# A change to a kernel

A Trainium2 kernel in Tile. Each change is traced through the code before it is run; then its result is given, and at the end why.

## The inputs

From the reference program:

~~~python
D_MODEL = 2048
BATCH = 1
SEQ = 256
DEPTH = 2
MEM_LEN = 256
N_HEADS = 12
MIX_WIDTH = 3 * D_MODEL // 4
HEAD_DIM = MIX_WIDTH // N_HEADS
DIFF_QK_DIM = HEAD_DIM // 2
N_KV_HEADS = 4
GQA_GROUP = N_HEADS // N_KV_HEADS
KV_WIDTH = N_KV_HEADS * HEAD_DIM
WINDOW = 128
BLOCK = 128
N_MEM_HEADS = 4
MEM_WIDTH = D_MODEL - MIX_WIDTH
MEM_HEAD_DIM = MEM_WIDTH // N_MEM_HEADS
D_FF = 4 * D_MODEL
N_BUCKETS = 32
MAX_DISTANCE = 128
RMS_EPS = 1e-6
NEG_INF = -1e30
N_LAYERS_A = (DEPTH + 1) // 2
N_LAYERS_B = DEPTH // 2
IN_A = 3 * MIX_WIDTH + MEM_WIDTH
IN_B = MIX_WIDTH + 2 * KV_WIDTH + MEM_WIDTH
kernel_name = "hybrid_diffattn_swa_sink_memxattn_encoder"
_drawn_inputs = setup_inputs
def setup_inputs(seed: int = 0) -> dict:
    key = jax.random.key(seed)
    ks = jax.random.split(key, 26)
    f32 = jnp.float32
    def w(k, shape, fan_in):
        return jax.random.normal(k, shape, f32) * fan_in ** -0.5
    def gain(k, shape):
        return 1.0 + 0.05 * jax.random.normal(k, shape, f32)
    x = jax.random.normal(ks[0], (BATCH, SEQ, D_MODEL), f32)
    mem = jax.random.normal(ks[1], (BATCH, MEM_LEN, D_MODEL), f32)
    offset = jax.random.randint(ks[2], (BATCH, 1), 0, 1024, dtype=jnp.int32)
    positions = offset + jnp.arange(SEQ, dtype=jnp.int32)[None, :]
    return {
        "x": x,
        "mem": mem,
        "positions": positions,
        "rel_bias": 0.5 * jax.random.normal(ks[3], (N_BUCKETS, N_HEADS), f32),
        "norm_attn": gain(ks[4], (DEPTH, D_MODEL)),
        "norm_mem": gain(ks[5], (DEPTH, D_MODEL)),
        "norm_mlp": gain(ks[6], (DEPTH, D_MODEL)),
        "w_in_a": w(ks[7], (N_LAYERS_A, D_MODEL, IN_A), D_MODEL),
        "a_q_norm": gain(ks[8], (N_LAYERS_A, DIFF_QK_DIM)),
        "a_k_norm": gain(ks[9], (N_LAYERS_A, DIFF_QK_DIM)),
        "a_lambda_q1": 0.1 * jax.random.normal(ks[10], (N_LAYERS_A, DIFF_QK_DIM), f32),
        "a_lambda_k1": 0.1 * jax.random.normal(ks[11], (N_LAYERS_A, DIFF_QK_DIM), f32),
        "a_lambda_q2": 0.1 * jax.random.normal(ks[12], (N_LAYERS_A, DIFF_QK_DIM), f32),
        "a_lambda_k2": 0.1 * jax.random.normal(ks[13], (N_LAYERS_A, DIFF_QK_DIM), f32),
        "a_subln": gain(ks[14], (N_LAYERS_A, HEAD_DIM)),
        "w_in_b": w(ks[15], (N_LAYERS_B, D_MODEL, IN_B), D_MODEL),
        "b_q_norm": gain(ks[16], (N_LAYERS_B, HEAD_DIM)),
        "b_k_norm": gain(ks[17], (N_LAYERS_B, HEAD_DIM)),
        "b_sink": 0.5 * jax.random.normal(ks[18], (N_LAYERS_B, N_HEADS), f32),
        "w_mem_kv": w(ks[19], (DEPTH, D_MODEL, 2 * MEM_WIDTH), D_MODEL),
        "m_q_norm": gain(ks[20], (DEPTH, MEM_HEAD_DIM)),
        "m_k_norm": gain(ks[21], (DEPTH, MEM_HEAD_DIM)),
        "w_out": w(ks[22], (DEPTH, MIX_WIDTH + MEM_WIDTH, D_MODEL), MIX_WIDTH + MEM_WIDTH),
        "w_up": w(ks[23], (DEPTH, D_MODEL, D_FF), D_MODEL),
        "w_down": w(ks[24], (DEPTH, D_FF, D_MODEL), D_FF),
    }
def setup_inputs(seed=0):
    import zlib
    import numpy as np
    out = dict(_drawn_inputs(seed))
    spreads = {}
    factors = {'norm_mem': 8.0,
     'a_lambda_q1': 8.0,
     'b_q_norm': 8.0,
     'b_k_norm': 8.0,
     'b_sink': 8.0,
     'm_q_norm': 8.0,
     'm_k_norm': 8.0,
     'a_lambda_q2': 3.134}
    for name, (base, spread) in spreads.items():
        noise = np.random.default_rng([zlib.crc32(name.encode()), seed]).standard_normal(out[name].shape)
        drawn = base * np.exp(spread * noise) if base else spread * noise
        out[name] = __import__('jax').numpy.asarray(drawn.astype(out[name].dtype))
    for name, factor in factors.items():
        out[name] = (out[name] * factor).astype(out[name].dtype)
    return out
~~~

## The kernel

This version passes the check below.

~~~python
import math
from collections import deque
from contextlib import ExitStack
import numpy as np
import concourse.bacc as bacc
import concourse.bass as bass
import concourse.tile as tile
from concourse import mybir
from concourse._compat import with_exitstack
from concourse.bass_utils import run_bass_kernel_spmd
from concourse.masks import make_identity
F32 = mybir.dt.float32
F32R = mybir.dt.float32r
BF16 = mybir.dt.bfloat16
I32 = mybir.dt.int32
AF = mybir.ActivationFunctionType
ALU = mybir.AluOpType
AX = mybir.AxisListType
P = 128
S = 256
D = 2048
KT = D // P
FF = 4 * D
EPS = 1e-6
NEG = -1e30
LOWEST = -3.0e38
LAM_INIT = 0.8 - 0.6 * math.exp(-0.3 * 0)
G_ATTN, G_MEM, G_MLP = 0, 2 * KT, 4 * KT
G_AQ, G_AK, G_BQ, G_BK = 96, 97, 98, 99
G_MQ, G_MK, G_SUB = 100, 102, 104
NG = 105
R_SINK = 256
NR = 268
@with_exitstack
def trunk(ctx: ExitStack, tc: tile.TileContext, xin, memin, pos, rel, gcol, rows,
          w_a, w_b, w_mem, w_out, w_up, w_down, out):
    nc = tc.nc
    cp = ctx.enter_context(tc.tile_pool(name="cp", bufs=1))
    wp = ctx.enter_context(tc.tile_pool(name="wp", bufs=4))
    xp = ctx.enter_context(tc.tile_pool(name="xp", bufs=1))
    tp = ctx.enter_context(tc.tile_pool(name="tp", bufs=1))
    pp = ctx.enter_context(tc.tile_pool(name="pp", bufs=4, space=bass.MemoryType.PSUM))
    dp = ctx.enter_context(tc.tile_pool(name="dp", bufs=1, space=bass.MemoryType.DRAM))
    uid = [0]
    def nm(s):
        uid[0] += 1
        return f"{s}{uid[0]}"
    def bank(tag="aux"):
        return pp.tile([P, 512], F32, tag=tag, name=nm(tag))
    def half(tag):
        return xp.tile([P, 2, 256], F32R, tag=tag, name=nm(tag), bufs=16 if tag == "x2" else 12)
    def blk(shape, dt):
        return xp.tile(shape, dt, tag="blk", name=nm("blk"), bufs=10)
    def big(shape):
        return xp.tile(shape, F32, tag="big", name=nm("big"), bufs=1)
    def t2k(shape, dt=F32):
        return tp.tile(shape, dt, tag="t2k", name=nm("t2k"), bufs=6)
    def t1k():
        return tp.tile([P, 256], F32, tag="t1k", name=nm("t1k"), bufs=4)
    def small(n):
        return tp.tile([P, n], F32, tag="sm", name=nm("sm"), bufs=24)
    def as32(t):
        return t.bitcast(F32)
    gc = cp.tile([P, NG], F32, name="gc")
    nc.sync.dma_start(gc, gcol)
    xT = cp.tile([P, KT, S], F32, name="xT")
    nc.scalar.preload_act_table_set("natural_log_exp_and_others")
    ident = cp.tile([P, P], F32, name="ident")
    make_identity(nc, ident)
    ones = cp.tile([P, P], F32, name="ones")
    nc.vector.memset(ones, 1.0)
    acc = cp.tile([P, S], F32, name="acc")
    r2 = cp.tile([P, S], F32, name="r2")
    gs = cp.tile([P, 5], F32, name="gs")
    neglam = cp.tile([P, 1], F32, name="neglam")
    rw = cp.tile([P, NR], F32, name="rw")
    def inv_sqrt(dst, src, n):
        y = small(n)
        nc.scalar.activation(y, src, AF.Ln)
        nc.scalar.activation(y, y, AF.Exp, scale=-0.5)
        e = small(n)
        nc.vector.tensor_tensor(e, y, y, op=ALU.mult)
        nc.vector.scalar_tensor_tensor(e, e, -0.5, src, op0=ALU.mult, op1=ALU.mult)
        nc.vector.scalar_tensor_tensor(dst, e, 1.5, y, op0=ALU.add, op1=ALU.mult)
    pending = deque()
    def tick(n=1):
        for _ in range(n if len(pending) < 24 else 2):
            if pending:
                pending.popleft()()
    def idle():
        pass
    def flush():
        while pending:
            pending.popleft()()
    def piece(src, parts=1):
        raw = wp.tile([P, 1024], F32, tag="raw", name=nm("raw"))
        hi = wp.tile([P, 1024], F32R, tag="hi", name=nm("hi"))
        lo = wp.tile([P, 1024], F32R, tag="lo", name=nm("lo"))
        n = 1024 // parts
        for i in range(parts):
            c = slice(i * n, (i + 1) * n)
            nc.sync.dma_start(raw[:, c], src[:, c])
            nc.scalar.copy(hi[:, c], raw[:, c])
            nc.vector.tensor_tensor(lo[:, c], raw[:, c], as32(hi)[:, c], op=ALU.subtract)
        return hi, lo
    def split_gain(hi, lo, src, g):
        nc.scalar.activation(hi, src, AF.Copy, scale=g)
        nc.vector.scalar_tensor_tensor(lo, src, g, as32(hi), op0=ALU.mult, op1=ALU.subtract)
    def split(hi, lo, src):
        nc.scalar.copy(hi, src)
        nc.vector.tensor_tensor(lo, src, as32(hi), op=ALU.subtract)
    def split_tok(hi, lo, src, g):
        split_gain(hi, lo, src, g)
    def make_x2(src, g, tag="x2"):
        t = half(tag)
        split_gain(t[:, 0, :], t[:, 1, :], src, g)
        return t
    def add_sq(k, src):
        if k == 0:
            nc.scalar.activation(acc, src, AF.Square)
        else:
            sq = t1k()
            nc.scalar.activation(sq, src, AF.Square)
            nc.gpsimd.tensor_tensor(acc, acc, sq, op=ALU.add)
    def tok_stats(st):
        ps = bank()
        for t in range(2):
            nc.tensor.matmul(ps[:, t:t + 1], lhsT=acc[:, t * P:(t + 1) * P], rhs=ones[:, 0:1], start=True, stop=True)
        e1 = small(2)
        nc.vector.tensor_scalar(e1, ps[:, 0:2], 1.0 / D, EPS, op0=ALU.mult, op1=ALU.add)
        nc.vector.tensor_scalar_mul(st[:, 0:2], e1, EPS)
        inv_sqrt(st[:, 2:4], e1, 2)
    def mlp_stats():
        ps = bank()
        nc.tensor.matmul(ps[:, 0:S], lhsT=ones, rhs=acc, start=True, stop=True)
        e1 = t1k()
        nc.vector.tensor_scalar(e1, ps[:, 0:S], 1.0 / D, EPS, op0=ALU.mult, op1=ALU.add)
        nc.vector.reciprocal(r2, e1)
    def chunk_tok(w, c, X2, before=None, parts=1):
        ps = [bank("mm") for _ in range(2)]
        for j in range(8):
            if before is not None:
                before(j)
            hi, lo = piece(w[c, j], parts if j < 2 else 1)
            for t in range(2):
                for kk in range(2):
                    k = 2 * j + kk
                    ws = slice(kk * 512, kk * 512 + 512)
                    xh = X2[k][:, 0, t * P:(t + 1) * P]
                    xl = X2[k][:, 1, t * P:(t + 1) * P]
                    nc.tensor.matmul(ps[t], lhsT=xh, rhs=hi[:, ws], start=(k == 0), stop=False)
                    nc.tensor.matmul(ps[t], lhsT=xl, rhs=hi[:, ws], start=False, stop=False)
                    nc.tensor.matmul(ps[t], lhsT=xh, rhs=lo[:, ws], start=False, stop=(k == KT - 1))
            tick()
        return ps
    def chunk_out(w, c, nj, x2_of, tag, steps=1, hold=0):
        ps = [bank(tag) for _ in range(4)]
        def mms(o, k, ws, hi, lo, x2):
            flat = x2.rearrange("p a s -> p (a s)")
            if k == 0:
                nc.tensor.matmul(ps[o], lhsT=hi[:, ws], rhs=flat, start=True, stop=False)
            nc.tensor.matmul(ps[o][:, 256:512], lhsT=lo[:, ws], rhs=x2[:, 0, :], start=False, stop=False)
            if k > 0:
                nc.tensor.matmul(ps[o], lhsT=hi[:, ws], rhs=flat, start=False, stop=(k == 2 * nj - 1))
        held = []
        for j in range(nj):
            hi, lo = piece(w[c, j])
            x2 = [x2_of(2 * j), x2_of(2 * j + 1)]
            if j >= nj - hold:
                held.append((j, hi, lo, x2))
                continue
            for kk in range(2):
                for o in range(4):
                    mms(o, 2 * j + kk, slice(kk * 512 + o * P, kk * 512 + (o + 1) * P), hi, lo, x2[kk])
            tick(steps)
        for o in range(4 if held else 0):
            for j, hi, lo, x2 in held:
                for kk in range(2):
                    mms(o, 2 * j + kk, slice(kk * 512 + o * P, kk * 512 + (o + 1) * P), hi, lo, x2[kk])
        return ps
    def norm_T(ps, st, nseg, g):
        dim = 512 // nseg
        qn = []
        ms = small(2 * nseg)
        rs = small(2 * nseg)
        for t in range(2):
            sq = t2k([P, 512])
            nc.scalar.activation(sq, ps[t], AF.Square)
            m = ms[:, t * nseg:(t + 1) * nseg]
            nc.vector.tensor_reduce(m, sq.rearrange("p (n d) -> p n d", d=dim), axis=AX.X, op=ALU.add)
            nc.vector.tensor_scalar(m, m, 1.0 / dim, st[:, t:t + 1], op0=ALU.mult, op1=ALU.add)
        inv_sqrt(rs, ms, 2 * nseg)
        for t in range(2):
            q = t2k([P, 512])
            nc.vector.tensor_tensor(q.rearrange("p (n d) -> p n d", d=dim), ps[t].rearrange("p (n d) -> p n d", d=dim),
                                    rs[:, t * nseg:(t + 1) * nseg].unsqueeze(2).broadcast_to([P, nseg, dim]), op=ALU.mult)
            qn.append(q)
        hi = blk([P, 4, S], F32R)
        lo = blk([P, 4, S], F32R)
        def tr(t):
            pt = bank()
            for h in range(4):
                nc.tensor.transpose(out=pt[:, h * P:(h + 1) * P], in_=qn[t][:, h * P:(h + 1) * P], identity=ident)
            v = pt.rearrange("p (h s) -> p h s", s=P)
            split_gain(hi[:, :, t * P:(t + 1) * P], lo[:, :, t * P:(t + 1) * P], v, g)
        pending.extendleft([lambda: tr(1), lambda: tr(0), idle])
        return hi, lo
    def val_f32(ps, st):
        v = blk([P, 2, 512], F32)
        for t in range(2):
            nc.scalar.activation(v[:, t, :], ps[t], AF.Copy, scale=st[:, 2 + t:3 + t])
        return v
    def val_split(ps, st):
        hi = blk([P, 2, 512], F32R)
        lo = blk([P, 2, 512], F32R)
        for t in range(2):
            split_tok(hi[:, t, :], lo[:, t, :], ps[t], st[:, 2 + t:3 + t])
        return hi, lo
    def transpose_p(p_of):
        pt = bank()
        for kt in range(2):
            for qt in range(2):
                nc.tensor.transpose(out=pt[:, kt * S + qt * P:kt * S + (qt + 1) * P], in_=p_of(qt)[:, kt * P:(kt + 1) * P], identity=ident)
        return pt
    def diff_head(hl, qT, kT, v, bias, H2, hg):
        box = {}
        def scores():
            box["s"] = []
            m = small(4)
            nm_ = small(4)
            sm = small(4)
            ps = [bank(), bank()]
            for qt in range(2):
                qs = slice(qt * P, (qt + 1) * P)
                for a, b in ((0, 0), (0, 1), (1, 0)):
                    for c in range(2):
                        r = slice(c * 64, c * 64 + 64)
                        nc.tensor.matmul(ps[c][:, qt * S:(qt + 1) * S], lhsT=qT[a][r, hl, qs], rhs=kT[b][r, hl, :],
                                         start=(a + b == 0), stop=(a == 1))
            for qt in range(2):
                s = t2k([P, 2, S])
                for c in range(2):
                    i = c * 2 + qt
                    nc.vector.tensor_tensor_reduce(s[:, c, :], ps[c][:, qt * S:(qt + 1) * S], bias[:, hg, qt, :], 1.0, LOWEST,
                                                   ALU.add, ALU.max, m[:, i:i + 1])
                    nc.vector.tensor_scalar_mul(nm_[:, i:i + 1], m[:, i:i + 1], -1.0)
                    nc.scalar.activation(s[:, c, :], s[:, c, :], AF.Exp, bias=nm_[:, i:i + 1], scale=1.0, accum_out=sm[:, i:i + 1])
                box["s"].append(s)
            box["sm"] = sm
        def values():
            sm = box["sm"]
            rec = small(2)
            nc.vector.reciprocal(rec, sm[:, 2:4])
            rho = small(2)
            nc.vector.scalar_tensor_tensor(rho, sm[:, 0:2], neglam[:, 0:1], rec, op0=ALU.mult, op1=ALU.mult)
            for qt in range(2):
                s = box["s"][qt]
                nc.vector.scalar_tensor_tensor(s[:, 0, :], s[:, 1, :], rho[:, qt:qt + 1], s[:, 0, :], op0=ALU.mult, op1=ALU.add)
            pt = transpose_p(lambda qt: box["s"][qt][:, 0, :])
            aT = t2k([P, 512])
            nc.scalar.copy(aT, pt)
            box["aT"] = aT
        def mix():
            sm = box["sm"]
            aT = box["aT"]
            po = bank()
            ss = small(2)
            for qt in range(2):
                o = po[:, qt * P:(qt + 1) * P]
                for kt in range(2):
                    nc.tensor.matmul(o, lhsT=aT[:, kt * S + qt * P:kt * S + (qt + 1) * P], rhs=v[:, kt, hl * P:(hl + 1) * P],
                                     start=(kt == 0), stop=(kt == 1))
                junk = t1k()
                nc.scalar.activation(junk[:, 0:P], o, AF.Square, accum_out=ss[:, qt:qt + 1])
            s2 = small(2)
            nc.vector.scalar_tensor_tensor(s2, sm[:, 0:2], EPS, sm[:, 0:2], op0=ALU.mult, op1=ALU.mult)
            nc.vector.scalar_tensor_tensor(ss, ss, 1.0 / P, s2, op0=ALU.mult, op1=ALU.add)
            rs = small(2)
            inv_sqrt(rs, ss, 2)
            on = t1k()
            nc.vector.tensor_tensor(on.rearrange("p (a e) -> p a e", e=P), po[:, 0:S].rearrange("p (a e) -> p a e", e=P),
                                    rs.unsqueeze(2).broadcast_to([P, 2, P]), op=ALU.mult)
            box["on"] = on
        def finish():
            pt = bank()
            for qt in range(2):
                nc.tensor.transpose(out=pt[:, qt * P:(qt + 1) * P], in_=box["on"][:, qt * P:(qt + 1) * P], identity=ident)
            t = half("h2")
            split_gain(t[:, 0, :], t[:, 1, :], pt[:, 0:S], gs[:, 4:5])
            H2[hg] = t
        return scores, values, mix, finish
    def plain_head(hl, kl, qT, kT, v, bias, sink, H2, hg, tag):
        box = {}
        def scores():
            ps = bank()
            for qt in range(2):
                qs = slice(qt * P, (qt + 1) * P)
                o = ps[:, qt * S:(qt + 1) * S]
                nc.tensor.matmul(o, lhsT=qT[0][:, hl, qs], rhs=kT[0][:, kl, :], start=True, stop=False)
                nc.tensor.matmul(o, lhsT=qT[0][:, hl, qs], rhs=kT[1][:, kl, :], start=False, stop=False)
                nc.tensor.matmul(o, lhsT=qT[1][:, hl, qs], rhs=kT[0][:, kl, :], start=False, stop=True)
            s = t2k([P, 2, S])
            nmx = small(2)
            sm = small(2)
            if bias is not None:
                m = small(2)
                for qt in range(2):
                    nc.vector.tensor_tensor_reduce(s[:, qt, :], ps[:, qt * S:(qt + 1) * S], bias[:, hg, qt, :], 1.0, LOWEST,
                                                   ALU.add, ALU.max, m[:, qt:qt + 1])
                nc.vector.tensor_scalar(nmx, m, sink, -1.0, op0=ALU.max, op1=ALU.mult)
                src = s
            else:
                src = ps.rearrange("p (a k) -> p a k", k=S)
                nc.vector.tensor_reduce(nmx, src, axis=AX.X, op=ALU.max, negate=True)
            for qt in range(2):
                nc.scalar.activation(s[:, qt, :], src[:, qt, :], AF.Exp, bias=nmx[:, qt:qt + 1], scale=1.0, accum_out=sm[:, qt:qt + 1])
            if sink is not None:
                es = small(2)
                nc.scalar.activation(es, nmx, AF.Exp, bias=sink, scale=1.0)
                nc.vector.tensor_tensor(sm, sm, es, op=ALU.add)
            rec = small(2)
            nc.vector.reciprocal(rec, sm)
            for qt in range(2):
                nc.vector.tensor_scalar_mul(s[:, qt, :], s[:, qt, :], rec[:, qt:qt + 1])
            box["s"] = s
        def values():
            pt = transpose_p(lambda qt: box["s"][:, qt, :])
            ah = t2k([P, 512], F32R)
            al = t2k([P, 512], F32R)
            split(ah, al, pt)
            box["a"] = (ah, al)
        def finish():
            ah, al = box["a"]
            po = bank()
            o = po[:, 0:S]
            es = slice(kl * P, (kl + 1) * P)
            for kt in range(2):
                ks = slice(kt * S, (kt + 1) * S)
                nc.tensor.matmul(o, lhsT=v[0][:, kt, es], rhs=ah[:, ks], start=(kt == 0), stop=False)
                nc.tensor.matmul(o, lhsT=v[0][:, kt, es], rhs=al[:, ks], start=False, stop=False)
                nc.tensor.matmul(o, lhsT=v[1][:, kt, es], rhs=ah[:, ks], start=False, stop=(kt == 1))
            t = half(tag)
            split(t[:, 0, :], t[:, 1, :], o)
            H2[hg] = t
        return scores, values, finish
    def pipeline(heads):
        n = len(heads)
        ns = len(heads[0])
        for i in range(n + ns - 1):
            for s in range(ns):
                h = i - s
                if 0 <= h < n:
                    pending.append(heads[h][s])
    bkt = dp.tile([4, 64 * S], BF16, name="bkt")
    bsv = dp.tile([P, 12 * 2 * S], F32, name="bsv")
    tabs = {}
    def bias_buckets0():
        pq = t1k().bitcast(I32)
        nc.sync.dma_start(pq, pos.rearrange("(a s) -> a s", a=1).broadcast_to([P, S]))
        pk = small(2).bitcast(I32)
        nc.sync.dma_start(pk, pos.rearrange("(t p) -> p t", p=P))
        dl = t2k([P, 2, S], I32)
        for t in range(2):
            nc.gpsimd.tensor_tensor(dl[:, t, :], pk[:, t:t + 1].broadcast_to([P, S]), pq, op=ALU.subtract)
        f = t2k([P, 2, S])
        nc.vector.tensor_copy(f, dl)
        n = t2k([P, 2, S])
        tabs["fn"] = (f, n)
        nc.vector.scalar_tensor_tensor(n, f, -1.0, f, op0=ALU.mult, op1=ALU.max)
    def bias_buckets1():
        f, n = tabs["fn"]
        b = t2k([P, 2, S])
        tabs["b"] = b
        nc.vector.tensor_scalar_min(b, n, 8.0)
        for thr in (12, 16, 23, 32):
            nc.vector.scalar_tensor_tensor(b, n, float(thr), b, op0=ALU.is_ge, op1=ALU.add)
    def bias_buckets2():
        f, n = tabs["fn"]
        b = tabs["b"]
        for thr in (46, 64, 91):
            nc.vector.scalar_tensor_tensor(b, n, float(thr), b, op0=ALU.is_ge, op1=ALU.add)
        nc.vector.tensor_scalar(f, f, 0.0, 16.0, op0=ALU.is_gt, op1=ALU.mult)
        bb = t1k().bitcast(BF16).rearrange("p (t k) -> p t k", k=S)
        nc.vector.tensor_tensor(bb, b, f, op=ALU.add)
        nc.sync.dma_start(bkt.rearrange("(t g) (r k) -> (g r) t k", t=2, k=S), bb)
    def bias_table():
        tab = cp.tile([P, 48], F32, name="tab")
        nc.vector.memset(tab, 0.0)
        for g in range(4):
            nc.sync.dma_start(tab[32 * g:32 * g + 32, 12 * g:12 * g + 12], rel)
        parts = []
        for i in range(3):
            part = cp.tile([P, 48], BF16, name=f"tab{i}")
            nc.vector.tensor_copy(part, tab)
            if i < 2:
                nc.vector.tensor_tensor(tab, tab, part, op=ALU.subtract)
            parts.append(part)
        it = cp.tile([P, 1], I32, name="iti")
        for g in range(4):
            nc.gpsimd.iota(it[32 * g:32 * g + 32, :], pattern=[[0, 1]], base=0, channel_multiplier=1)
        itf = cp.tile([P, 1], F32, name="itf")
        nc.vector.tensor_copy(itf, it)
        tabs["parts"], tabs["iota"] = parts, itf
    def bias_hot(i):
        bc = blk([P, 2048], BF16)
        for g in range(4):
            nc.sync.dma_start(bc[32 * g:32 * g + 32, :], bkt[g:g + 1, i * 2048:i * 2048 + 2048].broadcast_to([32, 2048]))
        oh = blk([P, 8, S], BF16)
        nc.vector.tensor_scalar(oh.rearrange("p r q -> p (r q)"), bc, tabs["iota"][:, 0:1], None, op0=ALU.is_equal)
        tabs[i] = oh
    def bias_rows(i, bias):
        oh = tabs[i]
        for qt in range(2):
            ps = bank()
            for r in range(8):
                for n, part in enumerate(tabs["parts"]):
                    nc.tensor.matmul(ps[:, r * 48:(r + 1) * 48], lhsT=oh[:, r, qt * P:(qt + 1) * P], rhs=part, start=(n == 0), stop=(n == 2))
            (nc.scalar.copy if qt else nc.vector.tensor_copy)(
                bias[:, :, qt, :].rearrange("p h (g r) -> p h g r", r=64)[:, :, :, 8 * i:8 * i + 8],
                ps[:, 0:384].rearrange("p (r g h) -> p h g r", g=4, h=12))
    def bias_save(bias):
        nc.sync.dma_start(bsv, bias.rearrange("p h t k -> p (h t k)"))
    def bias_load():
        bias = big([P, 12, 2, S])
        nc.sync.dma_start(bias.rearrange("p h t k -> p (h t k)"), bsv)
        a = bias[:, :, 0, P:S]
        nc.gpsimd.affine_select(out=a, in_=a, pattern=[[0, 12], [-1, P]], compare_op=ALU.is_ge, fill=NEG, base=0, channel_multiplier=1)
        b = bias[:, :, 1, 0:P]
        nc.gpsimd.affine_select(out=b, in_=b, pattern=[[0, 12], [1, P]], compare_op=ALU.is_ge, fill=NEG, base=0, channel_multiplier=-1)
        return bias
    def scalars():
        nc.sync.dma_start(rw, rows.broadcast_to([P, NR]))
        lv = rw[:, 0:256].rearrange("p (a b d) -> p a b d", a=2, b=2)
        pr = t1k()[:, 0:128].rearrange("p (a d) -> p a d", a=2)
        nc.vector.tensor_tensor(pr, lv[:, :, 0, :], lv[:, :, 1, :], op=ALU.mult)
        lm = small(2)
        nc.vector.tensor_reduce(lm, pr, axis=AX.X, op=ALU.add)
        le = small(2)
        nc.scalar.activation(le, lm, AF.Exp)
        nc.vector.tensor_tensor(neglam, le[:, 1:2], le[:, 0:1], op=ALU.subtract)
        nc.vector.tensor_scalar_add(neglam, neglam, -LAM_INIT)
        nc.vector.tensor_scalar_mul(gs[:, 0:1], gc[:, G_AQ:G_AQ + 1], 64 ** -0.5)
        nc.vector.tensor_scalar_mul(gs[:, 1:2], gc[:, G_BQ:G_BQ + 1], 128 ** -0.5)
        nc.vector.tensor_scalar_mul(gs[:, 2:4], gc[:, G_MQ:G_MQ + 2], 128 ** -0.5)
        nc.vector.tensor_scalar_mul(gs[:, 4:5], gc[:, G_SUB:G_SUB + 1], 1.0 - LAM_INIT)
    mst = cp.tile([P, 4], F32, name="mst")
    def mem_part(layer, qm, H2):
        M2 = [None] * KT
        box = {}
        def before(j):
            if j % 2 == 0:
                raw = wp.tile([P, 4, S], F32, tag="raw", name=nm("raw"))
                nc.sync.dma_start(raw, memin[:, 512 * j:512 * j + 1024].rearrange("p (k s) -> p k s", s=S))
                box["raw"] = raw
            for k in (2 * j, 2 * j + 1):
                src = box["raw"][:, k % 4, :]
                M2[k] = make_x2(src, gc[:, G_MEM + layer * KT + k:G_MEM + layer * KT + k + 1])
                if layer == 0:
                    add_sq(k, src)
        ps = chunk_tok(w_mem[layer], 0, M2, before)
        if layer == 0:
            tok_stats(mst)
        kT = norm_T(ps, mst, 4, gc[:, G_MK + layer:G_MK + layer + 1])
        vbox = [None, None]
        heads = [plain_head(h, h, qm, kT, vbox, None, None, H2, 12 + h, "x2") for h in range(4)]
        for h in range(4):
            pending.append(heads[h][0])
        ps = chunk_tok(w_mem[layer], 1, M2)
        flush()
        vbox[0], vbox[1] = val_split(ps, mst)
        pipeline([h[1:] for h in heads])
    def out_proj(layer, H2):
        X2 = [None] * KT
        for c in range(4):
            ps = chunk_out(w_out[layer], c, 8, lambda k: H2[k], "mm" if c % 2 == 0 else "aux", 2)
            for o in range(4):
                d = 4 * c + o
                t = t1k()
                nc.vector.tensor_tensor(t, ps[o][:, 256:512], xT[:, d, :], op=ALU.add)
                nc.vector.tensor_tensor(xT[:, d, :], ps[o][:, 0:256], t, op=ALU.add)
                X2[d] = make_x2(xT[:, d, :], gc[:, G_MLP + layer * KT + d:G_MLP + layer * KT + d + 1])
                add_sq(d, xT[:, d, :])
        return X2
    def mlp(layer, X2, last):
        hT = []
        wide = big([P, 6, 4, S])
        for c in range(16):
            ps = chunk_out(w_up[layer], c, 8, lambda k: X2[k], "mm" if c % 2 == 0 else "aux")
            if c == 0:
                mlp_stats()
            ht = wide[:, c] if c < 6 else blk([P, 4, S], F32)
            for o in range(4):
                t = t1k()
                nc.scalar.copy(t, ps[o][:, 256:512])
                nc.vector.tensor_tensor(t, ps[o][:, 0:256], t, op=ALU.add)
                nc.vector.scalar_tensor_tensor(ht[:, o, :], t, 0.0, t, op0=ALU.max, op1=ALU.mult)
            hT.append(ht)
        N2 = [None] * KT
        def h2_of(k):
            t = half("h2")
            split(t[:, 0, :], t[:, 1, :], hT[k // 4][:, k % 4, :])
            return t
        for c in range(4):
            ps = chunk_out(w_down[layer], c, 32, h2_of, "mm" if c % 2 == 0 else "aux", hold=2 if last and c == 3 else 0)
            for o in range(4):
                d = 4 * c + o
                t = t1k()
                nc.scalar.copy(t, ps[o][:, 256:512])
                nc.vector.tensor_tensor(t, ps[o][:, 0:256], t, op=ALU.add)
                nc.vector.tensor_tensor(t, t, r2, op=ALU.mult)
                nc.vector.tensor_tensor(xT[:, d, :], xT[:, d, :], t, op=ALU.add)
                if last:
                    nc.sync.dma_start(out[:, d * S:(d + 1) * S], xT[:, d, :])
                else:
                    N2[d] = make_x2(xT[:, d, :], gc[:, G_ATTN + KT + d:G_ATTN + KT + d + 1])
                    add_sq(d, xT[:, d, :])
        return N2
    X2 = [None] * KT
    st0 = cp.tile([P, 4], F32, name="st0")
    def first(j):
        nc.sync.dma_start(xT[:, 2 * j:2 * j + 2, :], xin[:, 512 * j:512 * j + 512].rearrange("p (k s) -> p k s", s=S))
        for k in (2 * j, 2 * j + 1):
            X2[k] = make_x2(xT[:, k, :], gc[:, G_ATTN + k:G_ATTN + k + 1])
            if k > 1:
                add_sq(k - 2, xT[:, k - 2, :])
    bias = big([P, 12, 2, S])
    pending.extend([idle] * 5 + [scalars, bias_buckets0, bias_buckets1, bias_buckets2, bias_table])
    for i in range(9):
        if i < 8:
            pending.append(lambda i=i: bias_hot(i))
        if i > 0:
            pending.append(lambda i=i: bias_rows(i - 1, bias))
    pending.append(lambda: bias_save(bias))
    H2 = [None] * KT
    for g in range(3):
        ps = chunk_tok(w_a, 6 + g, X2, first if g == 0 else None, 2 if g == 0 else 1)
        if g == 0:
            for k in (KT - 2, KT - 1):
                add_sq(k, xT[:, k, :])
            tok_stats(st0)
        v = val_f32(ps, st0)
        ps = chunk_tok(w_a, g, X2)
        qT = norm_T(ps, st0, 8, gs[:, 0:1])
        ps = chunk_tok(w_a, 3 + g, X2)
        kT = norm_T(ps, st0, 8, gc[:, G_AK:G_AK + 1])
        pipeline([diff_head(h, qT, kT, v, bias, H2, 4 * g + h) for h in range(4)])
    ps = chunk_tok(w_a, 9, X2)
    qm = norm_T(ps, st0, 4, gs[:, 2:3])
    mem_part(0, qm, H2)
    X2 = out_proj(0, H2)
    flush()
    X2 = mlp(0, X2, False)
    st1 = cp.tile([P, 4], F32, name="st1")
    H2 = [None] * KT
    bias = bias_load()
    ps = chunk_tok(w_b, 3, X2)
    tok_stats(st1)
    kT = norm_T(ps, st1, 4, gc[:, G_BK:G_BK + 1])
    ps = chunk_tok(w_b, 4, X2)
    vv = val_split(ps, st1)
    for g in range(3):
        ps = chunk_tok(w_b, g, X2)
        qT = norm_T(ps, st1, 4, gs[:, 1:2])
        pipeline([plain_head(h, (4 * g + h) // 3, qT, kT, vv, bias, rw[:, R_SINK + 4 * g + h:R_SINK + 4 * g + h + 1], H2, 4 * g + h, "h2")
                  for h in range(4)])
    ps = chunk_tok(w_b, 5, X2)
    qm = norm_T(ps, st1, 4, gs[:, 3:4])
    mem_part(1, qm, H2)
    X2 = out_proj(1, H2)
    flush()
    mlp(1, X2, True)
def _pieces(w):
    n, k, m = w.shape
    return np.ascontiguousarray(
        w.reshape(n, k // 256, 2, P, m // 512, 512).transpose(0, 4, 1, 3, 2, 5)).reshape(n, m // 512, k // 256, P, 1024)
def _cols(v):
    n, d = v.shape
    return v.reshape(n * (d // P), P).T
def _feature_major(x):
    return np.ascontiguousarray(x.reshape(S, KT, P).transpose(2, 1, 0)).reshape(P, KT * S)
def kernel(**inputs):
    a = {k: np.asarray(v) for k, v in inputs.items()}
    two = lambda v: np.concatenate([v, v], axis=1).T
    gcol = np.concatenate(
        [_cols(a["norm_attn"]), _cols(a["norm_mem"]), _cols(a["norm_mlp"]), two(a["a_q_norm"]), two(a["a_k_norm"]),
         a["b_q_norm"].T, a["b_k_norm"].T, a["m_q_norm"].T, a["m_k_norm"].T, a["a_subln"].T], axis=1)
    rows = np.concatenate([a["a_lambda_q1"], a["a_lambda_k1"], a["a_lambda_q2"], a["a_lambda_k2"], a["b_sink"]], axis=1)
    arrays = {
        "xin": _feature_major(a["x"][0]),
        "memin": _feature_major(a["mem"][0]),
        "pos": a["positions"].reshape(S),
        "rel": a["rel_bias"],
        "gcol": gcol,
        "rows": rows,
        "w_a": _pieces(a["w_in_a"])[0],
        "w_b": _pieces(a["w_in_b"])[0],
        "w_mem": _pieces(a["w_mem_kv"]),
        "w_out": _pieces(a["w_out"]),
        "w_up": _pieces(a["w_up"]),
        "w_down": _pieces(a["w_down"]),
    }
    nc = bacc.Bacc("TRN2", target_bir_lowering=False, num_devices=1)
    feed, args = {}, []
    for name, v in arrays.items():
        v = np.ascontiguousarray(v)
        feed[f"in_{name}"] = v
        args.append(nc.dram_tensor(f"in_{name}", v.shape, mybir.dt.from_np(v.dtype), kind="ExternalInput").ap())
    out = nc.dram_tensor("out", (P, KT * S), F32, kind="ExternalOutput").ap()
    with tile.TileContext(nc) as tc:
        trunk(tc, *args, out)
    r = run_bass_kernel_spmd(nc, [feed], core_ids=[0])
    y = np.asarray(r.results[0]["out"]).reshape(P, KT, S)
    return np.ascontiguousarray(y.transpose(2, 1, 0)).reshape(1, S, D)
~~~

## The check

Each version is built for the chip and then run in the instruction-level simulator with its race detector on. The run must end, and the outputs must be finite and agree with the reference within bounds. A version can fail by a data race, a semaphore race, a deadlock, NaN or inf, wrong values, a read of memory that it has not written, or a refusal by the build. The simulator fills memory that was never written with NaN and refuses most reads of bytes that still belong to an earlier tile. Tile gives a tile its slot at its first write; tiles of one tag take their slots in the order in which the code first writes them, while other ready work may be reordered; a deadlock over slots is found when the kernel is built. The race detector takes semaphore waits and drains, with what follows from them, as order. Queue order serves between TensorE's matmuls and transposes, except in the row-tile case below; on another engine it does not order a compute instruction's write after an earlier compute instruction's read, whatever the distance. It also counts as data races, when nothing orders them, two engines on one PSUM bank and 32-partition quadrant, reads included; two matmuls from different row tiles of one tiling mode into one bank and quadrant; and two Pool instructions in which different Q7 cores both read or both write the same 16 partitions, the cores being counted from each operand's start partition. A wait on an engine's compute instruction covers its earlier compute instructions. Most reads of SBUF or PSUM bytes last written under another tensor's name are refused, padding included.

## Change 1, to the kernel above

~~~diff
--- before.py
+++ after.py
@@ -24,6 +24,9 @@
 EPS = 1e-6
 NEG = -1e30
 LOWEST = -3.0e38
+GAP = 3
+BW = 14
+WAIT = 2
 LAM_INIT = 0.8 - 0.6 * math.exp(-0.3 * 0)
 G_ATTN, G_MEM, G_MLP = 0, 2 * KT, 4 * KT
 G_AQ, G_AK, G_BQ, G_BK = 96, 97, 98, 99
@@ -58,7 +61,7 @@
     def t1k():
         return tp.tile([P, 256], F32, tag="t1k", name=nm("t1k"), bufs=4)
     def small(n):
-        return tp.tile([P, n], F32, tag="sm", name=nm("sm"), bufs=24)
+        return tp.tile([P, n], F32, tag="sm", name=nm("sm"), bufs=36)
     def as32(t):
         return t.bitcast(F32)
     gc = cp.tile([P, NG], F32, name="gc")
@@ -82,23 +85,41 @@
         nc.vector.tensor_tensor(e, y, y, op=ALU.mult)
         nc.vector.scalar_tensor_tensor(e, e, -0.5, src, op0=ALU.mult, op1=ALU.mult)
         nc.vector.scalar_tensor_tensor(dst, e, 1.5, y, op0=ALU.add, op1=ALU.mult)
-    pending = deque()
+    tasks = []
+    clock = [0]
+    class Task:
+        def __init__(self, stages, after=(), wait=0, gap=GAP):
+            self.stages = deque(stages)
+            self.after = list(after)
+            self.gap = gap
+            self.ready = clock[0] + wait
+            tasks.append(self)
+        def can(self):
+            return all(not t.stages for t in self.after)
+        def step(self):
+            self.stages.popleft()()
+            self.ready = clock[0] + self.gap
+            if not self.stages:
+                tasks.remove(self)
     def tick(n=1):
-        for _ in range(n if len(pending) < 24 else 2):
-            if pending:
-                pending.popleft()()
-    def idle():
-        pass
+        clock[0] += 1
+        for _ in range(n):
+            for t in tasks:
+                if t.ready <= clock[0] and t.can():
+                    t.step()
+                    break
     def flush():
-        while pending:
-            pending.popleft()()
-    def piece(src, parts=1):
+        while tasks:
+            next(t for t in tasks if t.can()).step()
+    def piece(src, parts=1, lead=None):
         raw = wp.tile([P, 1024], F32, tag="raw", name=nm("raw"))
         hi = wp.tile([P, 1024], F32R, tag="hi", name=nm("hi"))
         lo = wp.tile([P, 1024], F32R, tag="lo", name=nm("lo"))
         n = 1024 // parts
         for i in range(parts):
             c = slice(i * n, (i + 1) * n)
+            if lead is not None:
+                lead(i)
             nc.sync.dma_start(raw[:, c], src[:, c])
             nc.scalar.copy(hi[:, c], raw[:, c])
             nc.vector.tensor_tensor(lo[:, c], raw[:, c], as32(hi)[:, c], op=ALU.subtract)
@@ -136,14 +157,14 @@
         e1 = t1k()
         nc.vector.tensor_scalar(e1, ps[:, 0:S], 1.0 / D, EPS, op0=ALU.mult, op1=ALU.add)
         nc.vector.reciprocal(r2, e1)
-    def chunk_tok(w, c, X2, before=None, parts=1):
+    def chunk_tok(w, c, X2, before=None, lead=None):
         ps = [bank("mm") for _ in range(2)]
         for j in range(8):
             if before is not None:
                 before(j)
-            hi, lo = piece(w[c, j], parts if j < 2 else 1)
-            for t in range(2):
-                for kk in range(2):
+            hi, lo = piece(w[c, j], 2 if lead else 1, lead and (lambda i: lead(2 * j + i)))
+            for kk in range(2):
+                for t in range(2):
                     k = 2 * j + kk
                     ws = slice(kk * 512, kk * 512 + 512)
                     xh = X2[k][:, 0, t * P:(t + 1) * P]
@@ -203,8 +224,8 @@
                 nc.tensor.transpose(out=pt[:, h * P:(h + 1) * P], in_=qn[t][:, h * P:(h + 1) * P], identity=ident)
             v = pt.rearrange("p (h s) -> p h s", s=P)
             split_gain(hi[:, :, t * P:(t + 1) * P], lo[:, :, t * P:(t + 1) * P], v, g)
-        pending.extendleft([lambda: tr(1), lambda: tr(0), idle])
-        return hi, lo
+        task = Task([lambda: (tr(0), tr(1))], wait=WAIT)
+        return (hi, lo), task
     def val_f32(ps, st):
         v = blk([P, 2, 512], F32)
         for t in range(2):
@@ -343,18 +364,10 @@
             split(t[:, 0, :], t[:, 1, :], o)
             H2[hg] = t
         return scores, values, finish
-    def pipeline(heads):
-        n = len(heads)
-        ns = len(heads[0])
-        for i in range(n + ns - 1):
-            for s in range(ns):
-                h = i - s
-                if 0 <= h < n:
-                    pending.append(heads[h][s])
     bkt = dp.tile([4, 64 * S], BF16, name="bkt")
     bsv = dp.tile([P, 12 * 2 * S], F32, name="bsv")
     tabs = {}
-    def bias_buckets0():
+    def bias_distance():
         pq = t1k().bitcast(I32)
         nc.sync.dma_start(pq, pos.rearrange("(a s) -> a s", a=1).broadcast_to([P, S]))
         pk = small(2).bitcast(I32)
@@ -362,26 +375,21 @@
         dl = t2k([P, 2, S], I32)
         for t in range(2):
             nc.gpsimd.tensor_tensor(dl[:, t, :], pk[:, t:t + 1].broadcast_to([P, S]), pq, op=ALU.subtract)
-        f = t2k([P, 2, S])
-        nc.vector.tensor_copy(f, dl)
-        n = t2k([P, 2, S])
-        tabs["fn"] = (f, n)
+        tabs["f"] = t2k([P, 2, S])
+        nc.vector.tensor_copy(tabs["f"], dl)
+    def bias_size():
+        f, n, b = tabs["f"], t2k([P, 2, S]), t2k([P, 2, S])
         nc.vector.scalar_tensor_tensor(n, f, -1.0, f, op0=ALU.mult, op1=ALU.max)
-    def bias_buckets1():
-        f, n = tabs["fn"]
-        b = t2k([P, 2, S])
-        tabs["b"] = b
         nc.vector.tensor_scalar_min(b, n, 8.0)
-        for thr in (12, 16, 23, 32):
-            nc.vector.scalar_tensor_tensor(b, n, float(thr), b, op0=ALU.is_ge, op1=ALU.add)
-    def bias_buckets2():
-        f, n = tabs["fn"]
-        b = tabs["b"]
-        for thr in (46, 64, 91):
-            nc.vector.scalar_tensor_tensor(b, n, float(thr), b, op0=ALU.is_ge, op1=ALU.add)
+        tabs["n"], tabs["b"] = n, b
+    def bias_steps(*at):
+        for thr in at:
+            nc.vector.scalar_tensor_tensor(tabs["b"], tabs["n"], float(thr), tabs["b"], op0=ALU.is_ge, op1=ALU.add)
+    def bias_side():
+        f = tabs["f"]
         nc.vector.tensor_scalar(f, f, 0.0, 16.0, op0=ALU.is_gt, op1=ALU.mult)
         bb = t1k().bitcast(BF16).rearrange("p (t k) -> p t k", k=S)
-        nc.vector.tensor_tensor(bb, b, f, op=ALU.add)
+        nc.vector.tensor_tensor(bb, tabs["b"], f, op=ALU.add)
         nc.sync.dma_start(bkt.rearrange("(t g) (r k) -> (g r) t k", t=2, k=S), bb)
     def bias_table():
         tab = cp.tile([P, 48], F32, name="tab")
@@ -402,11 +410,10 @@
         nc.vector.tensor_copy(itf, it)
         tabs["parts"], tabs["iota"] = parts, itf
     def bias_hot(i):
-        bc = blk([P, 2048], BF16)
-        for g in range(4):
-            nc.sync.dma_start(bc[32 * g:32 * g + 32, :], bkt[g:g + 1, i * 2048:i * 2048 + 2048].broadcast_to([32, 2048]))
         oh = blk([P, 8, S], BF16)
-        nc.vector.tensor_scalar(oh.rearrange("p r q -> p (r q)"), bc, tabs["iota"][:, 0:1], None, op0=ALU.is_equal)
+        hot = oh.rearrange("p r q -> p (r q)")
+        nc.sync.dma_start(hot, bkt[:, i * 2048:(i + 1) * 2048].unsqueeze(1).broadcast_to([4, 32, 2048]))
+        nc.vector.tensor_scalar(hot, hot, tabs["iota"][:, 0:1], None, op0=ALU.is_equal)
         tabs[i] = oh
     def bias_rows(i, bias):
         oh = tabs[i]
@@ -444,7 +451,7 @@
         nc.vector.tensor_scalar_mul(gs[:, 2:4], gc[:, G_MQ:G_MQ + 2], 128 ** -0.5)
         nc.vector.tensor_scalar_mul(gs[:, 4:5], gc[:, G_SUB:G_SUB + 1], 1.0 - LAM_INIT)
     mst = cp.tile([P, 4], F32, name="mst")
-    def mem_part(layer, qm, H2):
+    def mem_part(layer, qm, qd, H2):
         M2 = [None] * KT
         box = {}
         def before(j):
@@ -455,20 +462,22 @@
             for k in (2 * j, 2 * j + 1):
                 src = box["raw"][:, k % 4, :]
                 M2[k] = make_x2(src, gc[:, G_MEM + layer * KT + k:G_MEM + layer * KT + k + 1])
-                if layer == 0:
-                    add_sq(k, src)
+            if layer == 0 and j % 2 == 0:
+                for k in range(2 * j, 2 * j + 4):
+                    add_sq(k, box["raw"][:, k % 4, :])
+            if layer == 0 and j == 7:
+                tok_stats(mst)
         ps = chunk_tok(w_mem[layer], 0, M2, before)
-        if layer == 0:
-            tok_stats(mst)
-        kT = norm_T(ps, mst, 4, gc[:, G_MK + layer:G_MK + layer + 1])
+        kT, kd = norm_T(ps, mst, 4, gc[:, G_MK + layer:G_MK + layer + 1])
         vbox = [None, None]
         heads = [plain_head(h, h, qm, kT, vbox, None, None, H2, 12 + h, "x2") for h in range(4)]
-        for h in range(4):
-            pending.append(heads[h][0])
+        for h in heads:
+            Task(h[:1], (qd, kd))
         ps = chunk_tok(w_mem[layer], 1, M2)
         flush()
         vbox[0], vbox[1] = val_split(ps, mst)
-        pipeline([h[1:] for h in heads])
+        for h in heads:
+            Task(h[1:])
     def out_proj(layer, H2):
         X2 = [None] * KT
         for c in range(4):
@@ -517,36 +526,34 @@
         return N2
     X2 = [None] * KT
     st0 = cp.tile([P, 4], F32, name="st0")
-    def first(j):
-        nc.sync.dma_start(xT[:, 2 * j:2 * j + 2, :], xin[:, 512 * j:512 * j + 512].rearrange("p (k s) -> p k s", s=S))
-        for k in (2 * j, 2 * j + 1):
-            X2[k] = make_x2(xT[:, k, :], gc[:, G_ATTN + k:G_ATTN + k + 1])
-            if k > 1:
-                add_sq(k - 2, xT[:, k - 2, :])
+    def first(k):
+        nc.sync.dma_start(xT[:, k, :], xin[:, S * k:S * k + S])
+        X2[k] = make_x2(xT[:, k, :], gc[:, G_ATTN + k:G_ATTN + k + 1])
+        if k > 1:
+            add_sq(k - 2, xT[:, k - 2, :])
     bias = big([P, 12, 2, S])
-    pending.extend([idle] * 5 + [scalars, bias_buckets0, bias_buckets1, bias_buckets2, bias_table])
-    for i in range(9):
-        if i < 8:
-            pending.append(lambda i=i: bias_hot(i))
-        if i > 0:
-            pending.append(lambda i=i: bias_rows(i - 1, bias))
-    pending.append(lambda: bias_save(bias))
+    Task([scalars], wait=4)
+    prep = Task([bias_distance, bias_size, lambda: bias_steps(12, 16), lambda: bias_steps(23, 32), lambda: bias_steps(46, 64, 91),
+                 bias_side, bias_table], wait=5, gap=1)
+    rows_done = [Task([lambda i=i: bias_hot(i), lambda i=i: bias_rows(i, bias)], [prep], wait=BW) for i in range(8)]
+    Task([lambda: bias_save(bias)], rows_done)
     H2 = [None] * KT
     for g in range(3):
-        ps = chunk_tok(w_a, 6 + g, X2, first if g == 0 else None, 2 if g == 0 else 1)
+        ps = chunk_tok(w_a, 6 + g, X2, lead=first if g == 0 else None)
         if g == 0:
             for k in (KT - 2, KT - 1):
                 add_sq(k, xT[:, k, :])
             tok_stats(st0)
         v = val_f32(ps, st0)
         ps = chunk_tok(w_a, g, X2)
-        qT = norm_T(ps, st0, 8, gs[:, 0:1])
+        qT, qd = norm_T(ps, st0, 8, gs[:, 0:1])
         ps = chunk_tok(w_a, 3 + g, X2)
-        kT = norm_T(ps, st0, 8, gc[:, G_AK:G_AK + 1])
-        pipeline([diff_head(h, qT, kT, v, bias, H2, 4 * g + h) for h in range(4)])
+        kT, kd = norm_T(ps, st0, 8, gc[:, G_AK:G_AK + 1])
+        for h in range(4):
+            Task(diff_head(h, qT, kT, v, bias, H2, 4 * g + h), [qd, kd] + rows_done)
     ps = chunk_tok(w_a, 9, X2)
-    qm = norm_T(ps, st0, 4, gs[:, 2:3])
-    mem_part(0, qm, H2)
+    qm, qd = norm_T(ps, st0, 4, gs[:, 2:3])
+    mem_part(0, qm, qd, H2)
     X2 = out_proj(0, H2)
     flush()
     X2 = mlp(0, X2, False)
@@ -555,17 +562,18 @@
     bias = bias_load()
     ps = chunk_tok(w_b, 3, X2)
     tok_stats(st1)
-    kT = norm_T(ps, st1, 4, gc[:, G_BK:G_BK + 1])
+    kT, kd = norm_T(ps, st1, 4, gc[:, G_BK:G_BK + 1])
     ps = chunk_tok(w_b, 4, X2)
     vv = val_split(ps, st1)
     for g in range(3):
         ps = chunk_tok(w_b, g, X2)
-        qT = norm_T(ps, st1, 4, gs[:, 1:2])
-        pipeline([plain_head(h, (4 * g + h) // 3, qT, kT, vv, bias, rw[:, R_SINK + 4 * g + h:R_SINK + 4 * g + h + 1], H2, 4 * g + h, "h2")
-                  for h in range(4)])
+        qT, qd = norm_T(ps, st1, 4, gs[:, 1:2])
+        for h in range(4):
+            n = 4 * g + h
+            Task(plain_head(h, n // 3, qT, kT, vv, bias, rw[:, R_SINK + n:R_SINK + n + 1], H2, n, "h2"), [qd, kd])
     ps = chunk_tok(w_b, 5, X2)
-    qm = norm_T(ps, st1, 4, gs[:, 3:4])
-    mem_part(1, qm, H2)
+    qm, qd = norm_T(ps, st1, 4, gs[:, 3:4])
+    mem_part(1, qm, qd, H2)
     X2 = out_proj(1, H2)
     flush()
     mlp(1, X2, True)
~~~

### Trace

**1. The hunks in order.**
- Constants `GAP`, `BW`, `WAIT`; tag `sm` grows from 24 to 36 slots.
- `pending` becomes a list of `Task`s with a clock; `tick` runs the first ready task; `flush` ignores readiness.
- `piece` gains `lead`; `chunk_tok` uses halves and puts kk outside t.
- `norm_T` returns a task doing both transposes; `pipeline` goes.
- Bias preparation is cut into new stages; `bias_hot` uses one DMA into `oh` (tag `blk`) and compares in place.
- `mem_part` moves `add_sq` and `tok_stats` into `before`.
- `first(k)` loads one tile of `xT`; heads become tasks with dependencies.

**2. SBUF space.** wp 3·4·4096 = 49152; x2 32768; h2 24576; blk 40960; big 24576; t2k 12288; t1k 4096; sm 36·64 = 2304. The sum is 190720. cp with 32-byte padding: gc 448, xT 16384, ident and ones 1024, acc and r2 2048, gs and neglam 64, rw 1088, tab 192, three parts 288, iti, itf, mst, st0, st1 160, total 21696. All: 212416. The Trainium skill's SBUF page gives 224 − 16 KiB, about 208 KiB, that is 212992. It fits with a few hundred bytes left; padding of the small tiles to 64 would add 320 and still fit. Closes narrowly.

**3. `lead` and `first`.** For j=0, `lead(0)` loads `xT[:, 0, :]` and makes X2[0], then `lead(1)` makes X2[1]; j=7 gives k=14, 15. The halves 0:512 and 512:1024 are the two `ws` slices. `add_sq(k - 2...)` covers 0..13, and the loop after the chunk adds 14 and 15. With kk outside, `ps[t]` still starts at k=0 and stops at k=15, each t in its own bank, so no `first_mm` of one group clears the other. Closed.

**4. Clock, layer A.** Tick 4 runs `scalars`; ticks 5..11 run the seven prep stages. Hot stages 0, 1, 2 run at 14, 15, 16, rows at 17, 18, 19; then 3..5 at 20..25; hot 6, 7 at 26, 27; tick 28 transposes q; rows 6, 7 at 29, 30; save at 31; k transpose at 32. Head scores begin at 33, after `[qd, kd] + rows_done`. So `bias`, `gs`, qT and kT are written before their first reads.

**5. Can the diff heads overfill `t2k` (6)?** Each scores stage takes 2. 33, 34, 35 are scores of heads 0..2: six slots. With gap 3, tick 36 is `values` of head 0, which writes s in place, transposes it, and frees two before `aT` is written. 37 and 38 do the same, leaving three. Mixes come at 39..41, finishes at 42..44, head 3 at 45. The norm at clock 40 finds one live tile; at 64, two; at 80, three `aT`. At 24 two q tiles wait, plus two sq, then two k tiles: at most six. No cycle.

**6. `blk` (10) in layer A.** v, two q, two k for a group: five. v of group 1 comes at clock 32, q at 46, k at 50; head 3 of group 0 reads v at 51. Ten at most. v of group 2 at clock 56 follows that read. Three one-hot tiles at ticks 14..28 share only with v. Closed.

**7. Layer B, the tightest place.** Count ticks from the norm of group 0. Heads a: scores 3, 4, 5, values 6, 7, 8, finishes 9, 10, 11. After 8, six ah/al tiles are live when the next norm's sq wants one. The finish of a0 needs only an aux bank and an `h2` half, so its matmuls can go ahead and free two.

Later, qm's q tiles are written at 24 and transposed only at 39, and km's are written at 32. At 32 live are two qm tiles, c1's s, c2's s, and c0's ah and al: six. c1's transposes free one for sq0; c0's finish frees two. Then kq0, kq1 and c1's ah make six; c2's transposes free the slot for c1's al. c1's finish frees two for c2's ah and al; c2's finish frees two for c3's s. Aux order is pt(c1), po(c0), pt(c2), po(c1), ps(c3), po(c2), then qm's two pt, over four banks. Each link runs without a later tile of `t2k`. No deadlock.

**8. `blk` and `h2` in layer B.** k 2, v 2, and at 25 the q of groups 1 and 2 make eight. Group 1's heads have all read theirs by 23, so qm at 39 finds room. H2[0..11] use all twelve `h2` halves, and the last is filled by `flush()`.

**9. Are H2[12..15] filled in time?** After `flush`, four tasks hold values and finish. `tick(2)` after j=0 runs values 0 and 1, after j=1 values 2 and 3, after j=3 finishes 0 and 1, after j=4 finishes 2 and 3. j=6 reads H2[12]. In time.
Slots: four s plus ah0 and al0 make six; ah1, al1, ah2, al2 take s0..s3 after their transposes; ah3 and al3 wait for head 0's finish matmuls, which need one aux bank of four. The chain moves. The aux banks of c=1 come after all of these.

**10. `mem_part` statistics.** At even j, raw holds k=2j..2j+3 and `k % 4` gives 0..3. j=6 adds 12..15; `tok_stats(mst)` at j=7 reads the full acc. k=0 restarts acc by `Square` after st0's matmuls have read it; Tile orders that write after the read. `norm_T` reads mst later. Closed.

**11. `bias_hot`.** Does `bkt[:, ...].unsqueeze(1).broadcast_to([4, 32, 2048])` match `hot`, which is [128, 2048]? Both have 262144 elements; walking the source gives bucket row g to partitions 32g..32g+31, as the four old DMAs did. The destination steps partitions in dim 0 only, so the SBUF-side warning of the Trainium skill's DMA page is not met; a source may repeat. Whether `dma_start` accepts unequal ranks of equal count is not shown; it is a remaining risk of refusal. bkt is a tile written in `bias_side`, so its read is ordered. The `is_equal` reads and writes exactly the same bf16 range. The Trainium skill's VectorE page warns of partial overlap; here each port reads its own element before writing it. Values to 31 are exact in bf16.

**12. Bias values.** `min(n, 8)` plus seven steps, in order 12, 16, 23, 32, 46, 64, 91, plus 16 for f>0: the same formula. f, n, b and dl use four slots, free by tick 11.

**13. Weighing.** Slots, banks, order and values close. The riskiest new access is the single broadcast DMA of `bias_hot`; it is closed for data by `[4, 32, 2048]` against 128 partitions with equal counts, and its rank difference stays a small doubt, as does the margin of a few hundred bytes. The forecast is a pass.

Verdict before the run: it passes the check (chance of passing: 80 in 100).

### Result

The version passed the check.

## Why change 1 passed

A near version deadlocked:

~~~text
DeadlockException: Deadlock detected!
Tile t2k232_1507 (needed by I-1508, InstCustomDveAnt from kernel.py::261) is waiting for a slot of tag 't2k' of pool 'tp' (bufs=6); all of that tag's slots are held by t2k199_1355, t2k200_1362, t2k209_1404, t2k210_1411, t2k219_1453, t2k220_1460.
Tile mm363_2021 (needed by I-2029, InstMatmult from kernel.py::168) is waiting for a slot of tag 'mm' of pool 'pp' (bufs=4); all of that tag's slots are held by mm222_1470, mm223_1471, mm308_1791, mm309_1792.
[cut]
~~~

From that version to this one (the hunks that bear on the fault; 8 others are left out):

~~~diff
--- before.py
+++ after.py
@@ -25,5 +25,6 @@
 NEG = -1e30
 LOWEST = -3.0e38
-GAP = 4
+GAP = 3
+BW = 14
 WAIT = 2
 LAM_INIT = 0.8 - 0.6 * math.exp(-0.3 * 0)
@@ -97,5 +99,5 @@
         def step(self):
             self.stages.popleft()()
-            self.ready = clock[0] + GAP
+            self.ready = clock[0] + self.gap
             if not self.stages:
                 tasks.remove(self)
~~~

The deciding place is the six `t2k` slots in the diff-head schedule. Each `scores` writes two. With `GAP = 3`, ticks 33, 34 and 35 run scores of heads 0, 1, 2. At tick 36 head 0 is ready again, and being first in `tasks` it runs `values`, which needs no new `t2k` tile until both its `s` tiles have been transposed. Head 3's scores come only at 45.

The near version had `GAP = 4`, so head 0 became ready one tick too late and head 3's scores ran fourth. The message shows this: `t2k199`, `200`, `209`, `210`, `219`, `220` are three heads' pairs, ten names apart (seven in `scores`, three in `piece`), and `t2k232` is the fourth head's first.

Likely link closing the cycle: head 3's `m` is first written by that same `tensor_tensor_reduce`. Head 0's `rec` and `rho` come later under tag `sm`, so they cannot be written first, and head 0's slots are never released. The `mm363` wait then follows, since the next `norm_T` needs `t2k` behind `t2k232`. The deciding rule, first writes of a tag in code order, is the checker's stated rule; the message supplies the slots. No run of `GAP = 3` with `sm` at 24 is shown.

On a chip. No chip run of this version is shown, and a pass in the simulator leaves that open.

The trace in hindsight. Step 5 decided it: three heads fill six slots and "With gap 3, tick 36 is `values` of head 0". The recounted ticks agree. It did not name the `sm` order that makes a fourth scores fatal.

Step 6 is false in "share only with v": at tick 28 the q transposes write two more `blk` tiles while one-hot tiles 6 and 7 wait for ticks 29 and 30. That makes five of ten, harmless. Step 1 is false in saying that `mem_part` moves `add_sq` into `before`: it was there already and is only regrouped on even j; `tok_stats` alone moves in.

Step 13 called the `bias_hot` DMA the riskiest access; the near message points at `t2k`. Step 11 left open whether `dma_start` accepts unequal ranks, and step 13 the margin of a few hundred bytes; the pass settles both for the build and simulator.

To carry over. When stages of several heads are scheduled by a gap, count the slots all first stages take before the first head's next stage runs, and check whether that stage's own small tiles queue behind a blocked first write.
